# A change to a kernel

A Trainium2 kernel in raw Bass. Each change is traced through the code before it is run; then its result is given, and at the end why.

## The inputs

From the reference program:

~~~python
D_MODEL = 1024
BATCH = 1
SEQ = 1024
DEPTH = 1
HEAD_DIM = 64
N_HEADS_A = 8
WIDTH_A = N_HEADS_A * HEAD_DIM
DILATED_PATTERNS = ((128, 1), (512, 4), (2048, 16))
N_HEADS_B = 4
DIFF_DIM = HEAD_DIM
DIFF_V_DIM = 2 * DIFF_DIM
WIDTH_B = N_HEADS_B * DIFF_V_DIM
MIX_WIDTH = WIDTH_A + WIDTH_B
IN_PROJ_COLS = 3 * WIDTH_A + 3 * WIDTH_B
ROPE_THETA = 500000.0
ROT_DIM = HEAD_DIM // 4
BLOCK = 128
NORM_EPS = 1e-6
ATTN_SCALE = 1.0 / math.sqrt(HEAD_DIM)
PEER_HEADS = 8
N_KEYS = 128
N_EXPERTS = N_KEYS * N_KEYS
KEY_DIM = 128
PEER_TOPK = 16
TOKEN_CHUNK = 128
kernel_name = "hybrid_dilated_diffattn_peer"
_drawn_inputs = setup_inputs
def setup_inputs(seed: int = 0) -> dict:
    key = jax.random.key(seed)
    ks = jax.random.split(key, 19)
    f32 = jnp.float32
    L = DEPTH
    def nrm(k, shape, scale):
        return jax.random.normal(k, shape, f32) * scale
    def gain(k, shape):
        return 1.0 + 0.02 * jax.random.normal(k, shape, f32)
    return {
        "x": jax.random.normal(ks[0], (BATCH, SEQ, D_MODEL), f32),
        "attn_norm_g": gain(ks[1], (L, D_MODEL)),
        "w_in": nrm(ks[2], (L, D_MODEL, IN_PROJ_COLS), D_MODEL ** -0.5),
        "q_norm_a": gain(ks[3], (L, HEAD_DIM)),
        "k_norm_a": gain(ks[4], (L, HEAD_DIM)),
        "out_norm_a": gain(ks[5], (L, WIDTH_A)),
        "q_norm_b": gain(ks[6], (L, DIFF_DIM)),
        "k_norm_b": gain(ks[7], (L, DIFF_DIM)),
        "lambda_q1": nrm(ks[8], (L, DIFF_DIM), 0.1),
        "lambda_k1": nrm(ks[9], (L, DIFF_DIM), 0.1),
        "lambda_q2": nrm(ks[10], (L, DIFF_DIM), 0.1),
        "lambda_k2": nrm(ks[11], (L, DIFF_DIM), 0.1),
        "out_norm_b": gain(ks[12], (L, WIDTH_B)),
        "w_out": nrm(ks[13], (L, MIX_WIDTH, D_MODEL), MIX_WIDTH ** -0.5),
        "ffn_norm_g": gain(ks[14], (L, D_MODEL)),
        "w_peer_q": nrm(ks[15], (L, D_MODEL, PEER_HEADS * 2 * KEY_DIM), D_MODEL ** -0.5),
        "peer_sub_keys": nrm(ks[16], (L, PEER_HEADS, 2, N_KEYS, KEY_DIM), KEY_DIM ** -0.5),
        "peer_u": nrm(ks[17], (L, N_EXPERTS, D_MODEL), D_MODEL ** -0.5),
        "peer_v": nrm(ks[18], (L, N_EXPERTS, D_MODEL), (PEER_HEADS * PEER_TOPK) ** -0.5),
    }
def setup_inputs(seed=0):
    import zlib
    import numpy as np
    out = dict(_drawn_inputs(seed))
    spreads = {}
    factors = {'q_norm_a': 4.501,
     'k_norm_a': 5.583,
     'out_norm_a': 16.509,
     'q_norm_b': 5.618,
     'k_norm_b': 6.036,
     'lambda_k1': 8.0,
     'lambda_q2': 8.0,
     'out_norm_b': 21.368,
     'ffn_norm_g': 30.651}
    for name, (base, spread) in spreads.items():
        noise = np.random.default_rng([zlib.crc32(name.encode()), seed]).standard_normal(out[name].shape)
        drawn = base * np.exp(spread * noise) if base else spread * noise
        out[name] = __import__('jax').numpy.asarray(drawn.astype(out[name].dtype))
    for name, factor in factors.items():
        out[name] = (out[name] * factor).astype(out[name].dtype)
    return out
~~~

## The kernel

This version passes the check below. Parts that the changes do not touch are left out, as marked.

~~~python
import math
from contextlib import ExitStack
import numpy as np
import concourse.bass as bass
from concourse import mybir
F32 = mybir.dt.float32
U32 = mybir.dt.uint32
BF16 = mybir.dt.bfloat16
ALU = mybir.AluOpType
ACT = mybir.ActivationFunctionType
AX_X = mybir.AxisListType.X
P = 128
SEQ, D = 1024, 1024
TILES = SEQ // P
KC = D // P
HD = 64
HEADS_A, HEADS_B = 8, 4
MAPS = HEADS_A + 2 * HEADS_B
PATTERNS = ((128, 1), (512, 4), (2048, 16))
COLS = 512
ROT = HD // 4
HALF = ROT // 2
SCALE = 1.0 / math.sqrt(HD)
EPS = 1e-6
LAM_INIT = 0.8 - 0.6 * math.exp(0.0)
PH, NK, TOPK = 8, 128, 16
PICKS = PH * TOPK
NEG = -1e30
MASK_W = 2 * SEQ - P
SLOTS = 64
LAG = 24
ROWS_AT = 38
LAST_STAGE = TILES
NARROW = 3
IN_PSUM = 2
GROUPS = PICKS // TOPK
RU, RV = 5, 6
RW = 4
RD = 6
PAIR = 2
TOKS = P // PAIR
CUT = 256
PIECES = D // CUT
PRE_SLOTS = 18
EARLY = 3
Q_CHUNKS, K_CHUNKS, V_CHUNKS = (0, 1, 6, 7), (2, 3, 8, 9), (4, 5, 10, 11)
EARLY_ORDER = Q_CHUNKS + K_CHUNKS + V_CHUNKS
LATE_ORDER = V_CHUNKS[0:2] + Q_CHUNKS + V_CHUNKS[2:4] + K_CHUNKS
LOAD_CHUNKS = EARLY_ORDER + EARLY_ORDER + LATE_ORDER
TILE_GROUPS = ((0,), (1, 2), (3, 4, 5, 6, 7))
SLOTS_0 = (17, 18, 26, 28, 34, 35, 36, 38, 39, 41, 42, 44, 45, 47, 48, 50, 51, 53, 54, 55, 56, 57, 59, 60)
SLOTS_12 = tuple(range(0, 60, 2))
X_PLACES = ((-1, 0), (-1, 7), (-1, 10), (0, 58), (0, 59), (0, 60), (0, 61), (0, 62))
RX, RY = 5, 3
def lin(e, s):
    return e * SLOTS + s if e >= 0 else s - PRE_SLOTS
# ... lines 57 to 75 left out
def list_units():
# ... lines 77 to 82 left out
    for u in units:
        u.before = max((o.n for o in units[:u.n] if o.bank == u.bank), default=None)
# ... lines 85 to 87 left out
        if u.is_q and u.tile:
            u.store, stored = stored, stored + 1
        u.first = all(o.load != u.load for o in units[:u.n])
        u.last = all(o.load != u.load for o in units[u.n + 1:])
    return units
UNITS = list_units()
UNIT_AT = {u.slot: u for u in UNITS}
LOADS = len(LOAD_CHUNKS)
MID_LOAD = len(EARLY_ORDER)
LATE_LOAD = min(u.load for u in UNITS if u.tile >= EARLY)
LATE_UNIT = min(u.n for u in UNITS if u.tile >= EARLY)
LAST_OF_LOAD = {u.load: u for u in UNITS if u.last}
TURNS = sum(not u.is_v for u in UNITS)
def rows_at(e, s):
    return divmod(max(lin(e, s) + SLOTS - ROWS_AT, 0), SLOTS)
MOVE_PICK = PICKS * IN_PSUM + 2 * (SLOTS + 1 - ROWS_AT)
def x_at(e, s, back):
    found = [t for t, place in enumerate(X_PLACES) if lin(*place) == lin(e, s) - back]
    return found[0] if found else None
def unit_at(e, s, back):
    return UNIT_AT.get(lin(e, s) - back)
def turns_of(tile):
    return 1 + max(u.turn for u in UNITS if u.tile == tile and not u.is_v)
def stores_of(tile):
    return 1 + max(u.store for u in UNITS if u.tile == tile and u.is_q)
def products_of(tile):
    return 1 + max(u.n for u in UNITS if u.tile == tile)
W_OUT_CHUNKS = KC
def w_chunks(t):
    return 2 * PH + (W_OUT_CHUNKS if t < EARLY else 0)
def w_first(t):
    return sum(w_chunks(i) for i in range(t))
def w_place(t, i):
    if t < EARLY:
        if i < W_OUT_CHUNKS:
            return lin(t, 21 + i // 2)
        i -= W_OUT_CHUNKS
    return lin(t, 27 + 6 * (i // 4) + i % 4)
W_LIST = [(t, i) for t in range(TILES) for i in range(w_chunks(t))]
class Signal:
    def __init__(self, sem, per_tile, unit=1):
        self.sem, self.per_tile, self.unit = sem, per_tile, unit
    def at(self, tile, k):
        return tile * (self.per_tile * self.unit) + k * self.unit
class Chain:
    def __init__(self, eng, sem):
        self.eng, self.sem, self.k = eng, sem, 0
    def __call__(self, ins):
        self.k += 1
        ins.then_inc(self.sem, 1)
        self.eng.wait_ge(self.sem, self.k)
def hybrid_layer(nc, x, attn_norm_g, w_in, q_norm_a, k_norm_a, out_norm_a, q_norm_b, k_norm_b,
# ... lines 140 to 143 left out
    with ctx:
        def sb(name, shape, dt=F32):
            return ctx.enter_context(nc.sbuf_tensor(name, shape, dt))
        def sem(name):
            return ctx.enter_context(nc.semaphore(name))
        def signal(name, per_tile, unit=1):
            return Signal(sem(name), per_tile, unit)
        q_dram = nc.dram_tensor("q_scratch", [TILES, P, KC * P], F32, kind="Internal").ap()
        ident = sb("ident", [P, P])
        KT = sb("KT", [P, KC, SEQ])
        V = sb("V", [P, TILES, D])
# ... lines 155 to 158 left out
        BIG = 34624
        big = sb("big", [P, BIG])
        at = [0]
        def carve(cols):
            at[0] += cols
            assert at[0] <= BIG
            return big[:, at[0] - cols:at[0]]
# ... lines 166 to 173 left out
        S = carve(2 * SEQ).rearrange("p (b n) -> p b n", b=2)
        turned = carve(KC * P).rearrange("p (k n) -> p k n", k=KC)
        QT_flat = carve(KC * P)
        QT = QT_flat.rearrange("p (k n) -> p k n", k=KC)
# ... lines 178 to 221 left out
        LATE_MASK = SEQ - EARLY * P
# ... lines 223 to 227 left out
        def xnT(t):
            return xnT_late[:, t - EARLY] if t >= EARLY else KT[:, :, (5 + t) * P:(6 + t) * P]
# ... lines 230 to 234 left out
        psum = ctx.enter_context(nc.psum_tensor("psum", [P, 8, COLS], F32))
        pS, pAcc, pT = (psum[:, i:i + 2, :] for i in (0, 4, 6))
        pO_a, pO_b = psum[:, 3, :], psum[:, 2, :]
        pS_row = pS.rearrange("p b n -> p (b n)")
        hn_ps = psum[:, 1:3, :].rearrange("p b n -> p (b n)")
        def keys_bank(half):
            return psum[:, 2 - 2 * half:4 - 2 * half, :].rearrange("p b (k n) -> p (b k) n", n=P)
        def unit_bank(u):
            return pO_a if u.bank[0] == "O" else {"S": pS, "acc": pAcc, "T": pT}[u.bank[0]][:, u.bank[1], :]
        def score_bank(t, c):
            return pS[:, 0, 0:min(reach(t) - c * COLS, COLS)] if t >= NARROW else pS_row[:, 0:reach(t)]
        def out_bank(t, n):
            return pO_a if t >= NARROW and n else pS[:, n, :]
        def key_bank(t, h):
            return pO_a if t >= NARROW and h % 2 else pS[:, h % 2, :]
# ... lines 250 to 282 left out
        proj_ready = sem("proj_ready")
        late_used = sem("late_used")
        squared = sem("squared")
        unit_rms = sem("unit_rms")
        proj_kept = sem("proj_kept")
        rotated = sem("rotated")
        unit_turned = sem("unit_turned")
# ... lines 290 to 293 left out
        hn_moved = sem("hn_moved")
        p_ready = signal("p_ready", MAPS)
        mixed = signal("mixed", HEADS_B)
        p_turned = signal("p_turned", HEADS_A + HEADS_B)
# ... lines 298 to 329 left out
        def stages():
            for e in range(-1, LAST_STAGE + 1):
                yield e, e if 0 <= e < TILES else None
        def slots(e):
            return range(PRE_SLOTS if e < 0 else SLOTS if e < LAST_STAGE else ROWS_AT + LAG // 2 + 1)
        def u_tile(re):
            return re - 1 if 1 <= re <= TILES else None
        def v_pick(e, p):
            g = (e - 1) * PICKS + p - LAG
            return g if 0 <= g < SEQ else None
        def u_pick(p):
            return p // TOPK * TOPK + p % PAIR * (TOPK // PAIR) + p % TOPK // PAIR
        def half_rows(c):
            return slice(c * TOKS, (c + 1) * TOKS)
        def rows(ap, t):
            return ap[bass.ds(t * P, P), :]
        def col(vec, k):
            return vec.rearrange("(k p) -> p k", k=k)
        def reach(t):
            return (t + 1) * P
        def parts(t):
            return -(-reach(t) // COLS) if t >= NARROW else 1
        def part(t, m, c):
            return sum(MAPS * parts(i) for i in range(t)) + m * parts(t) + c
        def buffers_b(b):
            return b % 2, 1 - b % 2
        def wait_out(eng, t):
            if t < EARLY:
                eng.wait_ge(w_used, w_first(t) + W_OUT_CHUNKS)
            else:
                eng.wait_ge(out_ready, t - EARLY + 1)
        row = lambda z: z.rearrange("(a n) -> a n", a=1)
        @block.sync
        def _(sp):
            stored = [0, 0]
            def load_x(t):
                if t == EARLY:
                    sp.wait_ge(keys_turned, 2)
                if t == 5:
                    sp.wait_ge(lam_step, 4)
                sp.dma_start(V[:, t, :], rows(x, t)).then_inc(x_in[t], 16)
            def load_w_in(l):
                chunk = LOAD_CHUNKS[l]
                if l >= RX:
                    sp.wait_ge(proj_ready, LAST_OF_LOAD[l - RX].n + 1)
                sp.dma_start(w_in_ring[:, l % RX], w_in[:, chunk * CUT:(chunk + 1) * CUT].rearrange("(k p) n -> p k n", p=P))\
                  .then_inc(w_in_in[l % RX], 16)
            def load_w_mid(l):
                chunk, r = LOAD_CHUNKS[l], (l - MID_LOAD) % RY
                if l >= MID_LOAD + RY:
                    sp.wait_ge(proj_ready, LAST_OF_LOAD[l - RY].n + 1)
                sp.dma_start(w_in_mid[:, r], w_in[:, chunk * CUT:(chunk + 1) * CUT].rearrange("(k p) n -> p k n", p=P))\
                  .then_inc(w_mid_in[r], 16)
            def load_w_late(l, kq):
                chunk = LOAD_CHUNKS[l]
                if l == LATE_LOAD:
                    sp.wait_ge(proj_ready, LATE_UNIT)
                elif kq < 3:
                    sp.wait_ge(late_used, 3 * (l - 1 - LATE_LOAD) + kq + 1)
                else:
                    sp.wait_ge(proj_ready, LAST_OF_LOAD[l - 1].n + 1)
                sp.dma_start(w_in_late[:, 2 * kq:2 * kq + 2],
                             w_in[2 * kq * P:2 * (kq + 1) * P, chunk * CUT:(chunk + 1) * CUT]
                             .rearrange("(k p) n -> p k n", p=P)).then_inc(w_late_in[kq], 16)
            def load_w(m):
                t, i = W_LIST[m]
                if m >= RW:
                    sp.wait_ge(w_used, m - RW + 1)
                if t < EARLY and i < W_OUT_CHUNKS:
                    sp.dma_start(w_flat[:, m % RW], w_out[i * P:(i + 1) * P, :]).then_inc(w_loaded[m % RW], 16)
                else:
                    j, kp = divmod(i - (W_OUT_CHUNKS if t < EARLY else 0), 4)
                    sp.dma_start(w_ring[:, m % RW], w_peer_q[2 * kp * P:2 * (kp + 1) * P, j * COLS:(j + 1) * COLS]
                                 .rearrange("(k p) n -> p k n", p=P)).then_inc(w_loaded[m % RW], 16)
            def store_q(u):
                sp.wait_ge(turn_kept, u.turn + 1)
                sp.dma_start(q_dram[u.tile, :, 2 * u.part * P:2 * (u.part + 1) * P],
                             q_stage[:, u.store % 2].rearrange("p k n -> p (k n)")).then_inc(q_stored[u.store % 2], 16)
                stored[u.store % 2] += 1
            def load_qt(t):
                for r in range(2):
                    sp.wait_ge(q_stored[r], 16 * stored[r])
                sp.wait_ge(s_ready, part(t, 0, 0))
                if t > NARROW:
                    sp.wait_ge(o_normed.sem, o_normed.at(t - 1, 1))
                sp.wait_ge(h_added.sem, h_added.at(t - 1, 1))
                sp.dma_start(QT, q_dram[t]).then_inc(qt_loaded.sem, 16)
            def load_x2(t):
                if t >= 2:
                    sp.wait_ge(y_stored.sem, y_stored.at(t - 2, 1))
                sp.dma_start(hn[:, t % 2, :], rows(x, t)).then_inc(x2_loaded.sem, 16)
            def load_late_rest():
                sp.wait_ge(proj_kept, len(UNITS))
                sp.wait_ge(turn_kept, TURNS)
                sp.dma_start(mask_a[:, 0:LATE_MASK], c_mask_a[:, 0:LATE_MASK]).then_inc(masks_late, 16)
                sp.dma_start(mask_b[:, 0:LATE_MASK], c_mask_b[:, 0:LATE_MASK]).then_inc(masks_late, 16)
                for r in range(2):
                    sp.wait_ge(q_stored[r], 16 * stored[r])
                sp.dma_start(w_out_sb, w_out.rearrange("(k p) n -> p k n", p=P)).then_inc(w_out_in, 16)
# ... lines 429 to 435 left out
            sp.dma_start(mask_b[:, LATE_MASK:SEQ], c_mask_b[:, LATE_MASK:SEQ]).then_inc(consts_b, 16)
            sp.dma_start(gain_f[:, :], col(ffn_norm_g, KC), allow_slow_non_contiguous=True).then_inc(consts_b, 16)
            sp.dma_start(iota, c_iota).then_inc(consts_b, 16)
            sp.dma_start(gain_o[:, 0:KC // 2], col(out_norm_a, KC // 2), allow_slow_non_contiguous=True).then_inc(consts_b, 16)
            sp.dma_start(gain_o[:, KC // 2:KC], col(out_norm_b, KC // 2), allow_slow_non_contiguous=True).then_inc(consts_b, 16)
            for e, tf in stages():
                for s in slots(e):
# ... lines 443 to 482 left out
        def _(pool):
            def gather_u(g):
                t, p = divmod(g, PICKS)
                if g == 0:
                    pool.wait_ge(proj_ready, LAST_OF_LOAD[MID_LOAD - 1].n + 1)
                if p % TOPK == 0:
                    pool.wait_ge(idx_ready.sem, idx_ready.at(t, p // TOPK + 1))
                if g >= RU:
                    pool.wait_ge(u_used.sem, g - RU + 1)
                nc.gpsimd.indirect_dma_start(
                    out=u_ring[:, g % RU, :], out_offset=None, in_=peer_u,
                    in_offset=bass.IndirectOffsetOnAxis(ap=idx[:, t % 2, u_pick(p):u_pick(p) + 1], axis=0))\
                    .then_inc(u_loaded[g % RU], 16)
            def gather_v(g):
                t, p = divmod(g, PICKS)
                q, c = divmod(p, PAIR)
                if g >= RV:
                    pool.wait_ge(v_used.sem, g - RV + 1)
                nc.gpsimd.indirect_dma_start(
                    out=v_ring[:, g % RV, :], out_offset=None, in_=peer_v,
                    in_offset=bass.IndirectOffsetOnAxis(ap=idx_v[:, t % 2, c, q:q + 1], axis=0))\
                    .then_inc(v_loaded[g % RV], 16)
            for g in range(SEQ + LAG):
                if g < SEQ:
                    gather_u(g)
                if g >= LAG:
                    gather_v(g - LAG)
        @block.tensor
        def _(pe):
            def turn_x(t):
                if t == 0:
                    pe.wait_ge(ident_in, 16)
                pe.wait_ge(xn_ready, t + 1)
                if t:
                    pe.wait_ge(xnT_ready, t)
                if t == EARLY:
                    pe.wait_ge(qp_kept.sem, qp_kept.at(0, PH // 2))
                for k in range(KC):
                    last = nc.tensor.transpose(pT8[:, k, :], V[:, t, k * P:(k + 1) * P], ident[:, :])
                last.then_inc(xn_turned, 1)
            def turn_keys(half):
                if half == 0:
                    pe.wait_ge(ident_in, 16)
                    pe.wait_ge(keys_in, 16)
                for g in range(PH):
                    last = nc.tensor.transpose(keys_bank(half)[:, g, :], key_raw[:, half * PH + g, :], ident[:, :])
                last.then_inc(keys_turned, 1)
            def project(u):
                bank = unit_bank(u)
                late, mid = u.load >= LATE_LOAD, MID_LOAD <= u.load < LATE_LOAD
                pe.wait_ge(xnT_ready, u.tile + 1)
                if u.first and mid:
                    pe.wait_ge(w_mid_in[(u.load - MID_LOAD) % RY], 16 * ((u.load - MID_LOAD) // RY + 1))
                elif u.first and not late:
                    pe.wait_ge(w_in_in[u.load % RX], 16 * (u.load // RX + 1))
                if u.bank == ("O", 0) and u.place[0] < 0:
                    pe.wait_ge(keys_kept, 2)
                if u.before is not None:
                    pe.wait_ge(proj_kept, u.before + 1)
                if u.bank[0] == "S":
                    pe.wait_ge(selected.sem, selected.at(u.place[0] - 1, PH))
                if u.bank[0] == "T":
                    pe.wait_ge(qp_kept.sem, qp_kept.at(u.place[0] - 1, PH // 2))
                if u.bank[0] == "O" and u.place[0] >= 0:
                    pe.wait_ge(o_read.sem, o_read.at(u.place[0], 1))
                for k in range(KC):
                    if late and u.first and k % 2 == 0:
                        pe.wait_ge(w_late_in[k // 2], 16 * (u.load - LATE_LOAD + 1))
                    w = w_in_late[:, k, :] if late else w_in_mid[:, (u.load - MID_LOAD) % RY, k, :] if mid else w_in_ring[:, u.load % RX, k, :]
                    last = nc.tensor.matmul(bank[:, 0:CUT], xnT(u.tile)[:, k, :], w,
                                            start=(k == 0), stop=(k == KC - 1), skip_group_check=True)
                    if late and u.last and k % 2 and k < KC - 1:
                        last.then_inc(late_used, 1)
                last.then_inc(proj_ready, 1)
            def turn_unit(u):
                pe.wait_ge(rotated, u.turn + 1)
                if u.turn:
                    pe.wait_ge(turn_kept, u.turn)
                else:
                    pe.wait_ge(keys_kept, 2)
                if u.place[0] == 0:
                    pe.wait_ge(o_read.sem, o_read.at(0, 1))
                for k in range(2):
                    last = nc.tensor.transpose(pO_b[:, k * P:(k + 1) * P],
                                               raw[:, u.turn % 2, k * P:(k + 1) * P], ident[:, :])
                last.then_inc(unit_turned, 1)
            def bank_free(e, s, *banks):
                done = [u.n for u in UNITS if u.bank in banks and u.slot < lin(e, s)]
                if done:
                    pe.wait_ge(proj_kept, max(done) + 1)
                turns = [u.turn for u in UNITS if not u.is_v and u.slot + 3 < lin(e, s)]
                if ("O", 1) in banks and turns:
                    pe.wait_ge(turn_kept, max(turns) + 1)
            def scores(t, m, c):
                if m == 0 and c == 0:
                    pe.wait_ge(turn_kept, turns_of(t))
                    if t:
                        pe.wait_ge(qt_loaded.sem, qt_loaded.at(t - 1, 1))
                        pe.wait_ge(selected.sem, selected.at(t - 1, PH))
                    else:
                        pe.wait_ge(xnT_ready, EARLY)
                        pe.wait_ge(keys_kept, 2)
                else:
                    pe.wait_ge(s_masked, part(t, m, c))
                pair, half = m // 2, slice(m % 2 * HD, (m % 2 + 1) * HD)
                n, w = c * COLS, min(COLS, reach(t) - c * COLS)
                nc.tensor.matmul(pS[:, 0, 0:w], QT[half, pair, :], KT[half, pair, n:n + w], start=True, stop=True)\
                  .then_inc(s_ready, 1)
            def turn_p(t, a):
                if a < HEADS_A:
                    src = S[:, a % 2, :]
                    pe.wait_ge(p_ready.sem, p_ready.at(t, a + 1))
                else:
                    src = S[:, buffers_b(a - HEADS_A)[0], :]
                    pe.wait_ge(mixed.sem, mixed.at(t, a - HEADS_A + 1))
                if a:
                    pe.wait_ge(pT_ready.sem, pT_ready.at(t, a))
                elif t:
                    pe.wait_ge(qp_kept.sem, qp_kept.at(t - 1, PH // 2))
                    pe.wait_ge(xnT_ready, TILES)
                for k in range(t + 1):
                    last = nc.tensor.transpose(pT8[:, k, :], src[:, k * P:(k + 1) * P], ident[:, :])
                last.then_inc(p_turned.sem, 1)
            def times_v(t, a):
                pe.wait_ge(pT_ready.sem, pT_ready.at(t, a + 1))
                if a == 0:
                    pe.wait_ge(proj_kept, products_of(t))
                    bank_free(t, 2, ("O", 0), ("O", 1))
                if a == 0 and t:
                    pe.wait_ge(o_read.sem, o_read.at(t - 1, 1))
                if a == HEADS_A and t >= NARROW:
                    pe.wait_ge(o_a_read, t - NARROW + 1)
                if a < HEADS_A:
                    dst, c0, w = pO_a[:, a * HD:(a + 1) * HD], a * HD, HD
                else:
                    b = a - HEADS_A
                    dst, c0, w = (pO_a if t >= NARROW else pO_b)[:, b * P:(b + 1) * P], COLS + b * P, P
                for k in range(t + 1):
                    last = nc.tensor.matmul(dst, turned[:, k, :], V[:, k, c0:c0 + w], start=(k == 0), stop=(k == t))
                last.then_inc(o_ready.sem, 1)
            def turn_o(t):
                pe.wait_ge(o_normed.sem, o_normed.at(t, 1))
                bank_free(t, 19, ("T", 1))
                for k in range(KC):
                    last = nc.tensor.transpose(pT8[:, k, :], S[:, 0, k * P:(k + 1) * P], ident[:, :])
                last.then_inc(o_turned.sem, 1)
            def out_proj(t, k):
                if k == 0:
                    pe.wait_ge(oT_ready.sem, oT_ready.at(t, 1))
                    bank_free(t, 21, ("S", 1))
                    if t == EARLY:
                        pe.wait_ge(w_out_in, 16)
                m = w_first(t) + k
                if t < EARLY:
                    pe.wait_ge(w_loaded[m % RW], 16 * (m // RW + 1))
                w = w_flat[:, m % RW] if t < EARLY else w_out_sb[:, k, :]
                for n in range(2):
                    last = nc.tensor.matmul(out_bank(t, n), turned[:, k, :], w[:, n * COLS:(n + 1) * COLS],
                                            start=(k == 0), stop=(k == KC - 1))
                if t < EARLY:
                    last.then_inc(w_used, 1)
                elif k == KC - 1:
                    last.then_inc(out_ready, 1)
            def spread_gain(t):
                if t == 0:
                    pe.wait_ge(consts_b, 16 * 6)
                pe.wait_ge(oT_ready.sem, oT_ready.at(t, 1))
                for k in range(KC):
                    last = nc.tensor.transpose(pT8[:, k, :], gain_f[:, k:k + 1].to_broadcast((P, P)), ident[:, :])
                last.then_inc(gain_spread.sem, 1)
            def turn_hn(t):
                pe.wait_ge(hn_ready.sem, hn_ready.at(t, 1))
                for k in range(KC):
                    last = nc.tensor.transpose(pT8[:, k, :], hn[:, t % 2, k * P:(k + 1) * P], ident[:, :])
                last.then_inc(hn_turned.sem, 1)
            def expert_query(t, j, kp):
                n = 4 * j + kp
                if n == 0:
                    pe.wait_ge(hnT_ready.sem, hnT_ready.at(t, 1))
                if j >= 2 and kp == 0:
                    pe.wait_ge(qp_kept.sem, qp_kept.at(t, j - 1))
                m = w_first(t) + n + (W_OUT_CHUNKS if t < EARLY else 0)
                pe.wait_ge(w_loaded[m % RW], 16 * (m // RW + 1))
                for i in range(4):
                    for k in range(2):
                        last = nc.tensor.matmul(pT[:, j % 2, i * P:(i + 1) * P], w_ring[:, m % RW, k, i * P:(i + 1) * P],
                                                turned[:, 2 * kp + k, :], start=(kp == 0 and i == 0 and k == 0),
                                                stop=(kp == 3 and k == 1), skip_group_check=True)
                last.then_inc(w_used, 1)
            def key_scores(t, h):
                if h % 2 == 0:
                    pe.wait_ge(qp_kept.sem, qp_kept.at(t, h // 2 + 1))
                if h == 0:
                    pe.wait_ge(h_ready.sem, h_ready.at(t, 1))
                if h >= 2:
                    pe.wait_ge(selected.sem, selected.at(t, h - 1))
                for c in range(2):
                    last = nc.tensor.matmul(key_bank(t, h)[:, c * P:(c + 1) * P], qp[:, 2 * (h % 2) + c, :],
                                            keysT[:, 2 * h + c, :], start=True, stop=True)
                last.then_inc(sc_ready.sem, 1)
            def add_rows(g):
                t, p = divmod(g, PICKS)
                if p == 0 and t:
                    pe.wait_ge(y_ready.sem, y_ready.at(t - 1, 1))
                elif p == 0:
                    bank_free(0, 30, ("acc", 0), ("acc", 1))
                if p == 0:
                    pe.wait_ge(h_ready.sem, h_ready.at(t, 1))
                    for n in range(2):
                        last = nc.tensor.matmul(pAcc[:, n, :], ident[:, :], h[:, n * COLS:(n + 1) * COLS],
                                                start=True, stop=False, skip_group_check=True)
                    last.then_inc(h_added.sem, 1)
                for c in range(PAIR):
                    pe.wait_ge(v_loaded[(g + c) % RV], 16 * ((g + c) // RV + 1))
                pe.wait_ge(sel_ready.sem, g + PAIR)
                for n in range(2):
                    for c in range(PAIR):
                        last = nc.tensor.matmul(pAcc[half_rows(c), n, :], sel[:, (g + c) % RD, :],
                                                v_ring[:, (g + c) % RV, n * COLS:(n + 1) * COLS],
                                                start=False, stop=(p == PICKS - PAIR), skip_group_check=True)
                        if n == 1:
                            last.then_inc(v_used.sem, 1)
            def front(t, s, third):
                if third == 0:
                    if s < MAPS:
                        scores(t, s, 0)
                    if 21 <= s < 25:
                        out_proj(t, 2 * (s - 21))
                    if 27 <= s < 27 + 3 * PH and (s - 27) % 6 < 4:
                        expert_query(t, (s - 27) // 6, (s - 27) % 6)
                if third == 1:
                    if 2 <= s < 2 + HEADS_A:
                        times_v(t, s - 2)
                    if s in (11, 13, 15, 17):
                        times_v(t, HEADS_A + (s - 11) // 2)
                    if 21 <= s < 25:
                        out_proj(t, 2 * (s - 21) + 1)
                    if 31 <= s < 31 + 3 * PH and (s - 31) % 3 == 0:
                        key_scores(t, (s - 31) // 3)
                if third == 2:
                    if s < MAPS and parts(t) > 1:
                        scores(t, s, 1)
                    if 1 <= s < 1 + HEADS_A:
                        turn_p(t, s - 1)
                    if s in (10, 12, 14, 16):
                        turn_p(t, HEADS_A + (s - 10) // 2)
                    if s == 19:
                        turn_o(t)
                    if s == 24:
                        spread_gain(t)
                    if s == 26:
                        turn_hn(t)
            for e, tf in stages():
                for s in slots(e):
                    re, r = rows_at(e, s)
                    if e < 0 and s == 0:
                        turn_keys(0)
                    for third in range(3):
                        if tf is not None:
                            front(tf, s, third)
                        if third == 1:
                            g = v_pick(re, PAIR * r)
                            if g is not None:
                                add_rows(g)
                            u = unit_at(e, s, 0)
                            if u:
                                project(u)
                            u = unit_at(e, s, 3)
                            if u and not u.is_v:
                                turn_unit(u)
                    t = x_at(e, s, 1 if e >= 0 else 0)
                    if t is not None:
                        turn_x(t)
                    if e < 0 and s == 0:
                        turn_keys(1)
        @block.scalar
        def _(act_e):
            e = act_e
            e.dma_start(ident[:, :], c_ident).then_inc(ident_in, 16)
            e.dma_start(gain_x, col(attn_norm_g, KC), allow_slow_non_contiguous=True).then_inc(gain_in, 16)
            e.wait_ge(eps_set, 1)
            e.activation(rms_u[:, 0, 0:1], eps, ACT.Sqrt)
            def load_consts():
                e.dma_start(cos, c_cos.rearrange("(t p) n -> p t n", p=P)).then_inc(consts_in, 16)
                e.dma_start(sin, c_sin.rearrange("(t p) n -> p t n", p=P)).then_inc(consts_in, 16)
                for n, g in enumerate((q_norm_a, k_norm_a, q_norm_b, k_norm_b)):
                    e.dma_start(gain_qk[:, n, :], row(g).to_broadcast((P, HD))).then_inc(consts_in, 16)
            def load_lam():
                for n, z in enumerate((lambda_q1, lambda_q2, lambda_k1, lambda_k2)):
                    e.dma_start(lam_in[:, n, :], row(z).to_broadcast((P, HD))).then_inc(lam_loaded, 16)
            def norm_x(t):
                e.wait_ge(x_in[t], 16)
                e.activation(xnT(t), V[:, t, :].rearrange("p (k n) -> p k n", k=KC), ACT.Square, scale=1.0 / math.sqrt(D),
                             accum_out=mean_x[:, t:t + 1]).then_inc(x_squared, 1)
                e.wait_ge(x_squared, t + 1)
                e.activation(rms_x[:, t:t + 1], mean_x[:, t:t + 1], ACT.Sqrt, bias=eps).then_inc(x_root, 1)
                e.wait_ge(x_rms, t + 1)
                e.activation(V[:, t, :], V[:, t, :], ACT.Copy, scale=rms_x[:, t:t + 1]).then_inc(xn_ready, 1)
            def keep_keys(half):
                e.wait_ge(keys_turned, half + 1)
                e.activation(keysT[:, half * PH:(half + 1) * PH, :], keys_bank(half), ACT.Copy).then_inc(keys_kept, 1)
            def exp_lam():
                e.wait_ge(lam_step, 2)
                e.activation(lam_s, lam_s, ACT.Exp).then_inc(lam_exp, 1)
            def square_unit(u):
                e.wait_ge(proj_ready, u.n + 1)
                for h in range(4):
                    last = e.activation(squares[:, h * HD:(h + 1) * HD], unit_bank(u)[:, h * HD:(h + 1) * HD], ACT.Square,
                                        scale=SCALE, accum_out=mean_u[:, u.turn % 2, h:h + 1])
                last.then_inc(squared, 1)
                e.wait_ge(squared, u.turn + 1)
                e.activation(rms_u[:, u.turn % 2], mean_u[:, u.turn % 2], ACT.Sqrt, bias=eps).then_inc(unit_root, 1)
            def keep_unit(u):
                bank = unit_bank(u)
                if u.is_v:
                    e.wait_ge(proj_ready, u.n + 1)
                    last = e.activation(V[:, u.tile, u.part * CUT:(u.part + 1) * CUT], bank[:, 0:CUT], ACT.Copy)
                else:
                    e.wait_ge(unit_rms, u.turn + 1)
                    if u.turn >= 2:
                        e.wait_ge(unit_turned, u.turn - 1)
                    for h in range(4):
                        last = e.activation(raw[:, u.turn % 2, h * HD:(h + 1) * HD], bank[:, h * HD:(h + 1) * HD],
                                            ACT.Copy, scale=rms_u[:, u.turn % 2, h:h + 1])
                last.then_inc(proj_kept, 1)
            def keep_turn(u):
                e.wait_ge(unit_turned, u.turn + 1)
                blocks = slice(2 * u.part, 2 * u.part + 2)
                if u.store is not None:
                    if u.store >= 2:
                        e.wait_ge(q_stored[u.store % 2], 16 * (u.store // 2))
                    dst = q_stage[:, u.store % 2]
                elif u.is_q:
                    dst = QT[:, blocks, :]
                else:
                    dst = KT[:, blocks, u.tile * P:(u.tile + 1) * P]
                e.activation(dst, pO_b[:, 0:CUT].rearrange("p (k n) -> p k n", k=2), ACT.Copy)\
                 .then_inc(turn_kept, 1)
            def make_sel(g):
                t, p = divmod(g, PICKS)
                q, c = divmod(p, PAIR)
                if g == 0:
                    e.wait_ge(folded_ready, 1)
                if p % TOPK == 0:
                    e.wait_ge(act_ready.sem, g // TOPK + 1)
                if g >= RD:
                    e.wait_ge(v_used.sem, g - RD + 1)
                e.activation(sel[:, g % RD, :], folded, ACT.Copy, scale=act[:, t % 2, c, q:q + 1])\
                 .then_inc(sel_ready.sem, 1)
            def gelu(j):
                t, k = divmod(j, GROUPS)
                group = dot[:, t % 2, k * TOPK:(k + 1) * TOPK]
                e.wait_ge(u_used.sem, (j + 1) * TOPK)
                e.activation(group, group, ACT.Gelu).then_inc(gelu_done.sem, 1)
            def exp_scores(t, m):
                e.wait_ge(s_masked, part(t, m + 1, 0))
                if m == 0 and t:
                    e.wait_ge(o_read.sem, o_read.at(t - 1, 1))
                buf = m % 2 if m < HEADS_A else buffers_b((m - HEADS_A) // 2)[m % 2]
                row_ = S[:, buf, 0:reach(t)]
                e.activation(row_, row_, ACT.Exp, bias=neg_max[:, m:m + 1], scale=-1.0,
                             accum_out=den[:, m:m + 1]).then_inc(p_ready.sem, 1)
            def keep_pT(t, a):
                e.wait_ge(p_turned.sem, p_turned.at(t, a + 1))
                if a:
                    e.wait_ge(o_ready.sem, o_ready.at(t, a))
                elif t:
                    e.wait_ge(w_used, w_first(t))
                e.activation(turned[:, 0:t + 1, :], pT8[:, 0:t + 1, :], ACT.Copy).then_inc(pT_ready.sem, 1)
            def move_hn(t):
                e.wait_ge(hn_ready.sem, hn_ready.at(t, 1))
                if t > IN_PSUM:
                    e.wait_ge(u_used.sem, u_used.at(t, 0))
                else:
                    e.wait_ge(selected.sem, selected.at(t, PH))
                    e.wait_ge(turn_kept, TURNS)
                e.activation(hn_ps, hn[:, t % 2, :], ACT.Copy).then_inc(hn_moved, 1)
            def front_early(t, s):
                if s == 0 and t == IN_PSUM + 1:
                    move_hn(IN_PSUM)
                if s == ROWS_AT and t > IN_PSUM:
                    move_hn(t)
                if s < MAPS and parts(t) == 1:
                    exp_scores(t, s)
                if s == 18:
                    e.wait_ge(o_mean.sem, o_mean.at(t, 1))
                    e.activation(rms, ssq, ACT.Sqrt).then_inc(o_root.sem, 1)
                if s == 25:
                    e.wait_ge(h_ready.sem, h_ready.at(t, 1))
                    e.activation(S[:, 1, :], h, ACT.Square, scale=1.0 / math.sqrt(D), accum_out=ssq_h)\
                     .then_inc(h_summed.sem, 1)
                    e.wait_ge(h_summed.sem, h_summed.at(t, 1))
                    e.activation(rms_h, ssq_h, ACT.Sqrt, bias=eps).then_inc(h_root.sem, 1)
                if s in (44, 57):
                    half = (s - 44) // 13
                    e.wait_ge(gate_shifted.sem, gate_shifted.at(t, half + 1))
                    g = gate[:, t % 2, half * TOKS:(half + 1) * TOKS]
                    e.activation(g, g, ACT.Exp).then_inc(gate_exp.sem, 1)
            def front_late(t, s):
                if 1 <= s < 1 + HEADS_A:
                    keep_pT(t, s - 1)
                if s in (10, 12, 14, 16):
                    keep_pT(t, HEADS_A + (s - 10) // 2)
                if s < MAPS and parts(t) > 1:
                    exp_scores(t, s)
                if s == 26:
                    e.wait_ge(hn_turned.sem, hn_turned.at(t, 1))
                    wait_out(e, t)
                    e.activation(turned, pT8, ACT.Copy).then_inc(hnT_ready.sem, 1)
                if 30 <= s < 30 + 3 * PH and (s - 30) % 6 == 0:
                    j = (s - 30) // 6
                    e.wait_ge(w_used, w_first(t) + (W_OUT_CHUNKS if t < EARLY else 0) + 4 * (j + 1))
                    if j:
                        e.wait_ge(sc_ready.sem, sc_ready.at(t, 2 * j))
                    elif t:
                        e.wait_ge(sc_ready.sem, sc_ready.at(t - 1, PH))
                    e.activation(qp, pT[:, j % 2, :].rearrange("p (i n) -> p i n", i=4), ACT.Copy).then_inc(qp_kept.sem, 1)
            for stage, tf in stages():
                for s in slots(stage):
                    re, r = rows_at(stage, s)
                    for p in (2 * r + 2, 2 * r + 3):
                        g = v_pick(re, p)
                        if g is not None:
                            make_sel(g)
# ... lines 907 to 934 left out
        def _(dve):
            v = nc.vector
            def norm_x(t):
                dve.wait_ge(x_root, t + 1)
                v.reciprocal(rms_x[:, t:t + 1], rms_x[:, t:t + 1]).then_inc(x_rms, 1)
            def keep_xT(t):
                dve.wait_ge(xn_turned, t + 1)
                v.tensor_tensor(xnT(t), pT8, gain_x.unsqueeze(2).to_broadcast((P, KC, P)), ALU.mult).then_inc(xnT_ready, 1)
            def make_lam():
                dve.wait_ge(lam_loaded, 16 * 4)
                v.tensor_tensor(lam_pr, lam_in[:, 0:2, :], lam_in[:, 2:4, :], ALU.mult).then_inc(lam_step, 1)
                dve.wait_ge(lam_step, 1)
                v.tensor_reduce(lam_s, lam_pr, AX_X, ALU.add).then_inc(lam_step, 1)
            def end_lam():
                dve.wait_ge(lam_exp, 1)
                v.tensor_tensor(neg_lam[:, :], lam_s[:, 1:2], lam_s[:, 0:1], ALU.subtract).then_inc(lam_step, 1)
                dve.wait_ge(lam_step, 3)
                v.tensor_scalar(neg_lam[:, :], neg_lam[:, :], -LAM_INIT, None, ALU.add).then_inc(lam_step, 1)
                dve.wait_ge(lam_step, 4)
            def norm_unit(u):
                dve.wait_ge(unit_root, u.turn + 1)
                v.reciprocal(rms_u[:, u.turn % 2], rms_u[:, u.turn % 2]).then_inc(unit_rms, 1)
            def rotate_unit(u):
                dve.wait_ge(proj_kept, u.n + 1)
                g = raw[:, u.turn % 2].rearrange("p (g n) -> p g n", n=HD)
                st(v.tensor_tensor(g, g, gain_qk[:, u.gain:u.gain + 1, :].to_broadcast((P, 4, HD)), ALU.mult))
# ... lines 961 to 998 left out
            def mix(t, b):
                m, w = HEADS_A + 2 * b, reach(t)
                one, two = buffers_b(b)
                dve.wait_ge(p_ready.sem, p_ready.at(t, m + 2))
                st(v.reciprocal(ratio[:, b:b + 1], den[:, m + 1:m + 2]))
                st(v.scalar_tensor_tensor(ratio[:, b:b + 1], den[:, m:m + 1], neg_lam[:, :], ratio[:, b:b + 1],
                                          ALU.mult, ALU.mult))
                v.scalar_tensor_tensor(S[:, one, 0:w], S[:, two, 0:w], ratio[:, b:b + 1], S[:, one, 0:w],
                                       ALU.mult, ALU.add).then_inc(mixed.sem, 1)
            def read_o_a(t):
                dve.wait_ge(o_ready.sem, o_ready.at(t, HEADS_A))
                st(v.reciprocal(inv_den[:, 0:HEADS_A], den[:, 0:HEADS_A]))
                v.tensor_tensor(Q_a, pO_a.rearrange("p (h n) -> p h n", n=HD), wide(inv_den[:, 0:HEADS_A], HD),
                                ALU.mult).then_inc(o_a_read, 1)
            def read_o(t):
                dve.wait_ge(o_ready.sem, o_ready.at(t, HEADS_A + HEADS_B))
                if t < NARROW:
                    v.reciprocal(inv_den[:, 0:HEADS_A], den[:, 0:HEADS_A])
                st(v.reciprocal(inv_den[:, HEADS_A:HEADS_A + HEADS_B], den[:, HEADS_A:MAPS:2]))
                if t < NARROW:
                    v.tensor_tensor(O_a, pO_a.rearrange("p (h n) -> p h n", n=HD),
                                    wide(inv_den[:, 0:HEADS_A], HD), ALU.mult)
                v.tensor_tensor(O_b, (pO_b if t < NARROW else pO_a).rearrange("p (h n) -> p h n", n=P),
                                wide(inv_den[:, HEADS_A:HEADS_A + HEADS_B], P), ALU.mult).then_inc(o_read.sem, 1)
# ... lines 1023 to 1035 left out
            def norm_o(t):
                dve.wait_ge(o_root.sem, o_root.at(t, 1))
                st(v.reciprocal(rms, rms))
                st(v.tensor_scalar(rms[:, HEADS_A:], rms[:, HEADS_A:], 1.0 - LAM_INIT, None, ALU.mult))
                v.tensor_tensor(O_a, Q_a if t >= NARROW else O_a, wide(rms[:, 0:HEADS_A], HD), ALU.mult)
                v.tensor_tensor(O_b, O_b, wide(rms[:, HEADS_A:], P), ALU.mult).then_inc(o_normed.sem, 1)
            def keep_oT(t):
                dve.wait_ge(o_turned.sem, o_turned.at(t, 1))
                v.tensor_tensor(turned, pT8, gain_o[:, :].unsqueeze(2).to_broadcast((P, KC, P)), ALU.mult)\
                 .then_inc(oT_ready.sem, 1)
            def residual(t):
                wait_out(dve, t)
                dve.wait_ge(x2_loaded.sem, x2_loaded.at(t, 1))
                if t < NARROW:
                    v.tensor_tensor(h, pS_row, hn[:, t % 2, :], ALU.add).then_inc(h_ready.sem, 1)
                else:
                    v.tensor_tensor(h[:, 0:COLS], pS[:, 0, :], hn[:, t % 2, 0:COLS], ALU.add)
                    v.tensor_tensor(h[:, COLS:D], pO_a, hn[:, t % 2, COLS:D], ALU.add).then_inc(h_ready.sem, 1)
            def norm_h(t):
                dve.wait_ge(h_root.sem, h_root.at(t, 1))
                st(v.reciprocal(rms_h, rms_h))
                dve.wait_ge(gain_spread.sem, gain_spread.at(t, 1))
                v.scalar_tensor_tensor(hn[:, t % 2, :], h, rms_h, pT.rearrange("p b n -> p (b n)"),
                                       ALU.mult, ALU.mult).then_inc(hn_ready.sem, 1)
            def best16(values, spare, best, where):
                st(v.max(best[:, 0:8], values))
                v.max_index(where[:, 0:8], best[:, 0:8], values)
                st(v.match_replace(spare, best[:, 0:8], values, 3.0 * NEG))
                st(v.max(best[:, 8:16], spare))
                return v.max_index(where[:, 8:16], best[:, 8:16], spare)
            def select_part(t, h, c):
                if c == 0:
                    dve.wait_ge(sc_ready.sem, sc_ready.at(t, h + 1))
                last = best16(key_bank(t, h)[:, c * P:(c + 1) * P], cut[:, c * P:(c + 1) * P],
                              top_c[:, h, c, :], idx_c[:, h, c, :])
                if c == 1:
                    last.then_inc(selected.sem, 1)
                    dve.wait_ge(selected.sem, selected.at(t, h + 1))
            def select_pairs(t, h):
                st(v.tensor_tensor(cand.rearrange("p (i j) -> p i j", i=TOPK),
                                   top_c[:, h, 0, :].unsqueeze(2).to_broadcast((P, TOPK, TOPK)),
                                   top_c[:, h, 1:2, :].to_broadcast((P, TOPK, TOPK)), ALU.add))
                st(v.max(top_s[:, h, 0:8], cand))
            def select_rest(t, h):
                where, best = pos[:, h * TOPK:(h + 1) * TOPK], top_s[:, h, :]
                v.max_index(where[:, 0:8], best[:, 0:8], cand)
                st(v.match_replace(cand2, best[:, 0:8], cand, 3.0 * NEG))
                st(v.max(best[:, 8:16], cand2))
                st(v.max_index(where[:, 8:16], best[:, 8:16], cand2))
# ... lines 1085 to 1099 left out
            def four_heads(z, half):
                return z[:, half * TOKS:(half + 1) * TOKS].rearrange("p (h n) -> p h n", n=TOPK)
            def shift_gate(t, half):
                best = top_s[:, half * 4:(half + 1) * 4, :]
                v.tensor_tensor(four_heads(gate[:, t % 2, :], half), best, best[:, :, 0:1].to_broadcast((P, 4, TOPK)),
                                ALU.subtract).then_inc(gate_shifted.sem, 1)
            def norm_gate(t, half):
                g, total = four_heads(gate[:, t % 2, :], half), gsum[:, half * 4:(half + 1) * 4]
                dve.wait_ge(gate_exp.sem, gate_exp.at(t, half + 1))
                st(v.tensor_reduce(total, g, AX_X, ALU.add))
                st(v.reciprocal(total, total))
                st(v.tensor_tensor(g, g, total.unsqueeze(2).to_broadcast((P, 4, TOPK)), ALU.mult))
            def front_a(t, s):
                if s in (10, 12, 14, 16):
                    mix(t, (s - 10) // 2)
                if s == 10 and t >= NARROW:
                    read_o_a(t)
                if s < MAPS:
                    attention(t, s, 0)
                if s == 18:
# ... lines 1120 to 1138 left out
            def front_b(t, s):
                if s < MAPS and parts(t) > 1:
                    attention(t, s, 1)
                if s == 18:
# ... lines 1143 to 1151 left out
            def dot_row(t, p):
                g = t * PICKS + p
                dve.wait_ge(u_loaded[g % RU], 16 * (g // RU + 1))
                if g == MOVE_PICK or p == 0 and t > IN_PSUM:
                    dve.wait_ge(hn_moved, t - IN_PSUM + 1)
                elif p == 0:
                    dve.wait_ge(hn_ready.sem, hn_ready.at(t, 1))
                row_ = u_ring[:, g % RU, :]
                v.tensor_tensor_reduce(out=row_, in0=row_, in1=hn_ps if g >= MOVE_PICK else hn[:, t % 2, :], scale=1.0, scalar=0.0, op0=ALU.mult,
                                       op1=ALU.add, accum_out=dot[:, t % 2, p:p + 1]).then_inc(u_used.sem, 1)
            def weigh(k0):
                t, k = divmod(k0, GROUPS)
                cols = slice(k * TOPK, (k + 1) * TOPK)
                half = TOPK // PAIR
                q = slice(k * half, (k + 1) * half)
                dve.wait_ge(gelu_done.sem, k0 + 1)
                for c in range(PAIR):
                    mine = dot[half_rows(c), t % 2, cols].rearrange("p (q j) -> p q j", j=PAIR)
                    for j in range(PAIR):
                        last = v.tensor_tensor(act[half_rows(j), t % 2, c, q], mine[:, :, j],
                                               gate[half_rows(c), t % 2, k * TOPK + j * half:k * TOPK + (j + 1) * half], ALU.mult)
                last.then_inc(act_ready.sem, 1)
            def finish(t):
                row_ = hn[:, t % 2, :]
                dve.wait_ge(v_used.sem, v_used.at(t, PICKS))
                v.tensor_copy(row_, pAcc.rearrange("p b n -> p (b n)")).then_inc(y_ready.sem, 1)
            v.memset(eps, EPS).then_inc(eps_set, 1)
            dve.wait_ge(ident_in, 16)
            v.tensor_tensor(folded, ident[:, 0:TOKS], ident[:, TOKS:P], ALU.add).then_inc(folded_ready, 1)
            for e, tf in stages():
                for s in slots(e):
# ... lines 1183 to 1219 left out
def tables():
    pos = np.arange(SEQ, dtype=np.float32)
    inv_freq = np.float32(500000.0) ** (-np.arange(0, ROT, 2, dtype=np.float32) / np.float32(ROT))
    ang = (pos[:, None] * inv_freq[None, :]).astype(np.float32)
    dist = SEQ - P + np.arange(P)[:, None] - np.arange(MASK_W)[None, :]
    count = sum(((dist >= 0) & (dist % d == 0) & (dist <= w)).astype(np.int64) for w, d in PATTERNS)
    mask_a = np.where(count > 0, np.log(np.maximum(count, 1)) / SCALE, NEG).astype(np.float32)
    mask_b = np.where(dist >= 0, 0.0, NEG).astype(mybir.dt.np(BF16))
    return {"c_ident": np.eye(P, dtype=np.float32), "c_cos": np.cos(ang), "c_sin": np.sin(ang),
            "c_mask_a": mask_a, "c_mask_b": mask_b,
            "c_iota": np.broadcast_to(np.arange(TOPK, dtype=np.float32), (P, TOPK)).copy()}
NAMES = ("x", "attn_norm_g", "w_in", "q_norm_a", "k_norm_a", "out_norm_a", "q_norm_b", "k_norm_b",
         "lambda_q1", "lambda_k1", "lambda_q2", "lambda_k2", "out_norm_b", "w_out", "ffn_norm_g",
         "w_peer_q", "peer_sub_keys", "peer_u", "peer_v")
def kernel(**inputs):
# ... lines 1235 to 1239 left out
    for name, a in named:
        arrays[f"in_{name}"] = a
        args.append(nc.dram_tensor(f"in_{name}", a.shape, mybir.dt.from_np(a.dtype), kind="ExternalInput").ap())
    args.append(nc.dram_tensor("out_h", (SEQ, D), F32, kind="ExternalOutput").ap())
# ... lines 1244 to 1247 left out
~~~

## The check

Each version is built for the chip and then run in the instruction-level simulator with its race detector on. The run must end, and the outputs must be finite and agree with the reference within bounds. A version can fail by a data race, a semaphore race, a deadlock, NaN or inf, wrong values, a read of memory that it has not written, or a refusal by the build. The simulator fills memory that was never written with NaN and refuses most reads of bytes that still belong to an earlier tile.

## Change 1, to the kernel above

~~~diff
--- before.py
+++ after.py
@@ -702,7 +702,12 @@
                                                 start=False, stop=(p == PICKS - PAIR), skip_group_check=True)
                         if n == 1:
                             last.then_inc(v_used.sem, 1)
+            def keep_pace():
+                nc.tensor.matmul(pAcc[:, 1, CUT:CUT + P], ident[:, :], ident[:, :], start=True, stop=True,
+                                 skip_group_check=True)
             def front(t, s, third):
+                if t == 0 and third != 1 and s < MAPS + 5:
+                    keep_pace()
                 if third == 0:
                     if s < MAPS:
                         scores(t, s, 0)
~~~

### Trace

1. The diff in order.
 - Hunk line 1 adds `keep_pace()`: one fp32 matmul on the tensor engine, both operands `ident[:, :]`, destination `pAcc[:, 1, CUT:CUT + P]`, `start=True, stop=True`, with no wait and no increment.
 - Hunk line 2 calls it in `front` when `t == 0 and third != 1 and s < MAPS + 5`. MAPS is 8 + 2*4 = 16, so s runs 0..20 of stage 0, thirds 0 and 2: 42 matmuls.
 - `pAcc` is `psum[:, 4:6, :]`, so index 1 is bank 5, columns 256..383, bytes 1024..1535 of the 2 KiB bank.

2. Operand legality. The matmul is 128 x 128 by 128 x 128, fp32, from SBUF into one bank. `ident` is loaded by the scalar queue's DMA under `ident_in`; the first PE work, `turn_keys(0)` in stage -1, does `pe.wait_ge(ident_in, 16)`. That precedes every `keep_pace` in PE order, so the operand holds data.

3. Does `start=True` in bank 5 break an accumulation? The Trainium skill's PSUM page says the first matmul of a group clears the written bits of the whole bank in the quadrants it touches. An open group there would lose its sum. `project(u)` issues its eight matmuls k = 0..7 in one call, and `keep_pace` runs in `front`, before or after that call and never inside it. `add_rows` opens its long group on `pAcc` at g = 0: `rows_at(0, s)` gives lin 26 + s, so re = 1, r = 0 at s = 38, and `v_pick(1, 2r)` reaches 0 at r = 12, s = 50. The last `keep_pace` is at s = 20. No group is broken.

4. Can its values reach an output? Units write and read `bank[:, 0:CUT]`, columns 0..255. At s = 50 `add_rows` overwrites all 512 columns with `start=True` before `finish` reads them. Columns 256..383 are dead data, and the numbers are untouched.

5. Who else uses bank 5 before s = 21? `unit_bank` maps `"acc"` to `pAcc[:, u.bank[1], :]`, and `bank_free(0, 30, ("acc", 0), ("acc", 1))` shows units there before slot 30 of stage 0. `list_units` is partly left out, and exact banks are unseen. In stage -1 an "S" or "T" unit would wait on `selected.at(-2, ...)` or `qp_kept.at(-2, ...)`, a negative value; the explicit stage -1 case is `("O", 0)`. Tile 0's twelve units therefore appear to share O0, acc0 and acc1.

6. Is the scalar engine done with bank 5 at the first `keep_pace`? The readers are `square_unit` and `keep_unit`; the latter, for V, does `e.wait_ge(proj_ready, u.n + 1)`, copies `bank[:, 0:CUT]`, then increments `proj_kept`. The first `keep_pace` sits at stage 0, s = 0, third 0, ahead of `scores(0, 0, 0)` and its `turn_kept` wait.

7. PE waits before that point: `project` waits `proj_kept` only for `u.before`, the previous unit in the same bank; `turn_unit` waits `rotated`, for Q and K units only. `EARLY_ORDER` ends with four V units, which have no turn. With three banks in rotation the last three units, n = 9, 10, 11, have no successor in their bank before stage 0, so none has its copy awaited. The `proj_kept` wait for them is `pe.wait_ge(proj_kept, products_of(t))`, value 12, in `times_v(0, 0)` at s = 2, third 1. By then five `keep_pace` calls have gone: s = 0 and 1, thirds 0 and 2, and s = 2, third 0.

8. Do disjoint columns save it? The Trainium skill's PSUM page says a TensorE write and a ScalarE read of one bank and quadrant collide even at disjoint columns. The matmul covers all four quadrants, and so does the copy. Nothing orders the pair.

9. Middle and end. At s = 10 the `times_v` wait has covered tile 0's units. Slots 17 and 18 hold new units whose banks are unseen; if either is acc1, calls through s = 20 meet its reads as well. No semaphore count changes, so no wait is starved.

10. Weighing: values, accumulation bits and semaphores hold. The fault that stands is the unordered write to bank 5 at the start of stage 0 against the scalar engine's copy of a late tile 0 unit. It depends on the left-out bank assignment, which the printed waits point to strongly. The forecast is a PSUM bank conflict reported as a data race.

Verdict before the run: it fails with a data race (chance of passing: 17 in 100).

### Result

The version failed with a data race.

~~~text
PsumBankConflict: PSUM bank conflict (core 0): Activation READ(psum) and the earlier PE WRITE(psum) both use PSUM bank 5, partitions 0-31, and nothing orders them: the earlier instruction is PE instruction #153 and engine Activation is only synchronized with PE instructions through #144.
Prior Instruction I-9101 :  PE Matmult out=[dt.float32@psum_set+2816:[[4096, 128], [1, 128]]] in=[dt.float32@ident_set:[[128, 128], [1, 128]], dt.float32@ident_set:[[128, 128], [1, 128]]] start_tensor_calc=True stop_tensor_calc=True tile_size=(128, 128) tile_position=(0, 0) 
Current Instruction I-17569 : ACT Activation wait:S[proj_ready]>=11 out=[dt.float32@V_set+512:[[8192, 128], [1, 256]]] in=[dt.float32@psum_set+2560:[[4096, 128], [1, 256]], 0, 1, 0] func=ActivationFunctionType.Copy  update:S[proj_kept]++1
~~~

## Trying a fix

Steps 6 to 8 found this: the Matmult at psum+2816 is `keep_pace` in bank 5, and the Activation waiting for `proj_ready` >= 11 is the `keep_unit` copy of unit 10. A repair needs a bank without pending readers, and an ordering if a unit takes that bank; bank 1 keeps all 42 calls.

~~~diff
--- before.py
+++ after.py
@@ -703,10 +703,11 @@
                         if n == 1:
                             last.then_inc(v_used.sem, 1)
-            def keep_pace():
-                nc.tensor.matmul(pAcc[:, 1, CUT:CUT + P], ident[:, :], ident[:, :], start=True, stop=True,
+            def keep_pace(s, third):
+                bank_free(0, s + third // 2, ("S", 1))
+                nc.tensor.matmul(pS[:, 1, CUT:CUT + P], ident[:, :], ident[:, :], start=True, stop=True,
                                  skip_group_check=True)
             def front(t, s, third):
                 if t == 0 and third != 1 and s < MAPS + 5:
-                    keep_pace()
+                    keep_pace(s, third)
                 if third == 0:
                     if s < MAPS:
~~~

Tile 0's scores use only bank 0, the key copies out of bank 1 are awaited through `keys_kept`, and `out_proj` first writes bank 1 at s = 21. Units at slots 17 and 18 likely may use it; `bank_free` then awaits their copies, including the unit just issued before third 2. The new risk is that such a wait stands before work the left-out scalar or vector order needs first, which would deadlock. That seems less likely than a pass. Chance of passing: 84 in 100.

The patched version passed the check.

The run confirms that the reported conflict is gone, that no new race shows and that no wait deadlocks; the patched version was not run on a chip. The patch cures the fault and gives up no call. It does not show whether the `bank_free` wait was needed apart from the bank move: that units at slots 17 and 18 may use bank 1 was a guess at left-out lines. No other place needs mending.

## Why change 1 failed

The deciding rule comes from the Trainium skill's PSUM page: a TensorE write and a ScalarE read that nothing orders conflict in one bank and quadrant, even at disjoint columns. Before the change, bank 5 was protected by `proj_kept`: `project` waits for the previous unit in its bank, and `bank_free` stands before `add_rows`. `keep_pace` had neither.

A chip would be harmed if the accesses overlap: the page reports `PSUM_COLLISION` and wrong reads for a TensorE write against a ScalarE read. The overlap itself was not run.

The trace in hindsight. The forecast before the run of the change was right. Step 7 decided it, and step 8 added that disjoint columns do not help. Recounted, these hold: 42 calls, five before `times_v(0, 0)`, the value 12 of its wait, and `add_rows` from s = 50.

Steps 5 and 7 rested on left-out lines: the three banks and their rotation were a guess. The message settles only what was needed, that unit 10 is in bank 5. Step 9's doubt about acc1 at slots 17 to 20 is not settled by the message; the patched version still has its calls there, but in bank 1.

To carry over. When a matmul without waits is added to a PSUM bank that other stages use, find the reads and writes by other engines of that bank in the same 32-partition quadrants, and the wait that orders each before or after the matmul, since separate columns of one bank do not protect.
